# A change to a kernel

A Trainium2 kernel in Tile. Each change is traced through the code before it is run; then its result is given, and at the end why.

## The inputs

From the reference program:

~~~python
D_MODEL = 1024
BATCH = 1
SEQ = 512
DEPTH = 2
CONV_CH = 512
N_HEADS = 8
HEAD_DIM = 64
ATTN_CH = N_HEADS * HEAD_DIM
D_MIX = CONV_CH + ATTN_CH
D_IN = 2 * CONV_CH + 3 * ATTN_CH
CONV_K = 31
GRID_W = 64
WIN_R = 8
WIN_C = 16
Q_CB = 16
N_CB = GRID_W // Q_CB
BAND_C = Q_CB + WIN_C
D_FF = 2816
N_EXPERTS = 8
TOP_K = 2
D_FF_EXPERT = 3584
MOE_BLK = 128
N_DENSE = (DEPTH + 1) // 2
N_MOE = DEPTH // 2
D_PLE = 256
LN_EPS = 1e-5
DEEPNORM_ALPHA = (2.0 * DEPTH) ** 0.25
DEEPNORM_BETA = (8.0 * DEPTH) ** -0.25
kernel_name = "hybrid_conformer_natten_moe_deepnorm_encoder"
_drawn_inputs = setup_inputs
def setup_inputs(seed: int = 0) -> dict:
    key = jax.random.key(seed)
    ks = jax.random.split(key, 32)
    f32 = jnp.float32
    nrm = lambda k, shape, s: jax.random.normal(k, shape, f32) * s
    gain = lambda k, shape: 1.0 + 0.02 * jax.random.normal(k, shape, f32)
    return {
        "x": jax.random.normal(ks[0], (BATCH, SEQ, D_MODEL), f32),
        "p": jax.random.normal(ks[1], (DEPTH, BATCH, SEQ, D_PLE), f32),
        "ln_in_g": gain(ks[2], (D_MODEL,)),
        "ln_in_b": nrm(ks[3], (D_MODEL,), 0.02),
        "w_in": nrm(ks[4], (DEPTH, D_MODEL, D_IN), D_MODEL ** -0.5),
        "b_in": nrm(ks[5], (DEPTH, D_IN), 0.02),
        "conv_w": nrm(ks[6], (DEPTH, CONV_K, CONV_CH), CONV_K ** -0.5),
        "conv_b": nrm(ks[7], (DEPTH, CONV_CH), 0.02),
        "conv_ln_g": gain(ks[8], (DEPTH, CONV_CH)),
        "conv_ln_b": nrm(ks[9], (DEPTH, CONV_CH), 0.02),
        "rpb": nrm(ks[10], (DEPTH, N_HEADS, 2 * WIN_R - 1, 2 * WIN_C - 1), 0.02),
        "w_out": nrm(ks[11], (DEPTH, D_MIX, D_MODEL), D_MIX ** -0.5 * DEEPNORM_BETA),
        "b_out": nrm(ks[12], (DEPTH, D_MODEL), 0.02),
        "ln1_g": gain(ks[13], (DEPTH, D_MODEL)),
        "ln1_b": nrm(ks[14], (DEPTH, D_MODEL), 0.02),
        "ffn_w1": nrm(ks[15], (N_DENSE, D_MODEL, D_FF), D_MODEL ** -0.5),
        "ffn_w3": nrm(ks[16], (N_DENSE, D_MODEL, D_FF), D_MODEL ** -0.5),
        "ffn_w2": nrm(ks[17], (N_DENSE, D_FF, D_MODEL), D_FF ** -0.5 * DEEPNORM_BETA),
        "w_router": nrm(ks[18], (N_MOE, D_MODEL, N_EXPERTS), D_MODEL ** -0.5),
        "moe_w1": nrm(ks[19], (N_MOE, N_EXPERTS, D_MODEL, D_FF_EXPERT), D_MODEL ** -0.5),
        "moe_w3": nrm(ks[20], (N_MOE, N_EXPERTS, D_MODEL, D_FF_EXPERT), D_MODEL ** -0.5),
        "moe_w2": nrm(ks[21], (N_MOE, N_EXPERTS, D_FF_EXPERT, D_MODEL), D_FF_EXPERT ** -0.5 * DEEPNORM_BETA),
        "ple_w": nrm(ks[22], (DEPTH, D_PLE, D_MODEL), D_PLE ** -0.5 * DEEPNORM_BETA),
        "ple_gate_w": nrm(ks[23], (DEPTH, D_MODEL, D_MODEL), D_MODEL ** -0.5),
        "ple_gate_b": nrm(ks[24], (DEPTH, D_MODEL), 0.02),
        "ln2_g": gain(ks[25], (DEPTH, D_MODEL)),
        "ln2_b": nrm(ks[26], (DEPTH, D_MODEL), 0.02),
    }
def setup_inputs(seed=0):
    import zlib
    import numpy as np
    out = dict(_drawn_inputs(seed))
    spreads = {}
    factors = {'b_in': 6.306,
     'conv_b': 4.451,
     'conv_ln_g': 4.884,
     'conv_ln_b': 6.48,
     'rpb': 52.245,
     'ple_gate_b': 24.908,
     'b_out': 3.021}
    for name, (base, spread) in spreads.items():
        noise = np.random.default_rng([zlib.crc32(name.encode()), seed]).standard_normal(out[name].shape)
        drawn = base * np.exp(spread * noise) if base else spread * noise
        out[name] = __import__('jax').numpy.asarray(drawn.astype(out[name].dtype))
    for name, factor in factors.items():
        out[name] = (out[name] * factor).astype(out[name].dtype)
    return out
~~~

## The kernel

This version passes the check below. Parts that the changes do not touch are left out, as marked.

~~~python
from contextlib import ExitStack
import numpy as np
import concourse.bass as bass
import concourse.tile as tile
from concourse import mybir
from concourse._compat import with_exitstack
from concourse.masks import make_identity
F32 = mybir.dt.float32
F32R = mybir.dt.float32r
F16 = mybir.dt.float16
I32 = mybir.dt.int32
U32 = mybir.dt.uint32
AF = mybir.ActivationFunctionType
OP = mybir.AluOpType
AX = mybir.AxisListType
PSUM = bass.MemoryType.PSUM
DRAM = bass.MemoryType.DRAM
P = 128
T = 512
TB = T // P
D = 1024
KD = D // P
DEPTH = 2
CH = 512
CB = CH // P
NH = 8
KW = 31
GW = 64
ROWS = T // GW
QC = 16
BAND = 32
NCB = GW // QC
BAND0 = [min(max(j * QC - 8, 0), GW - BAND) for j in range(NCB)]
DFF = 2816
FB = DFF // P
DPLE = 256
NE = 8
FE = 3584
EPS = 1e-5
ALPHA = (2.0 * DEPTH) ** 0.25
NEG = -1.0e30
C_BIN, C_CW, C_CB, C_CG, C_CLB, C_L1G, C_L1B, C_L2G, C_L2B, C_N = 0, 20, 144, 148, 152, 156, 164, 172, 180, 188
RANKS = (0, 1, 2, 3, 7, 6, 5, 4)
LEVELS = (tuple(range(128, 513, 32)), (128, 160, 192, 256, 320, 384, 448, 512), (64, 128, 160, 192, 256, 352), (64, 128, 160, 192, 256),
          (64, 96, 128), (64, 96, 128, 160), (64, 96, 128, 160, 192), (64, 96, 128, 160, 192, 256))
NL = max(len(l) for l in LEVELS)
NB = max(len(l) for l in LEVELS[4:])
def _possible(p, a, b):
    low = LEVELS[p][a - 1] + 1 if a else 0
    low = max(low, LEVELS[4 + p][b - 1] + 1 if b else 0)
    if p == 0:
        low = max(low, 2 * T // NE)
    need = LEVELS[4 + p][b - 1] + 1 if b else 0
    return low <= LEVELS[p][a] and (p + 1) * low + (NE - 2 * p - 1) * need <= 2 * T and (p > 0 or low + (NE - 1) * LEVELS[p][a] >= 2 * T)
@with_exitstack
def encoder_kernel(ctx: ExitStack, tc: tile.TileContext, A: dict, out: bass.AP, dbg=None):
    nc = tc.nc
    dbg = dbg or {}
    stop = dbg.get("stop", "")
    const = ctx.enter_context(tc.tile_pool(name="const", bufs=1))
    small = ctx.enter_context(tc.tile_pool(name="small", bufs=4))
    res = ctx.enter_context(tc.tile_pool(name="res", bufs=1))
    wraw = ctx.enter_context(tc.tile_pool(name="wraw", bufs=3))
    mpool = ctx.enter_context(tc.tile_pool(name="mpool", bufs=2))
    psum = ctx.enter_context(tc.tile_pool(name="psum", bufs=6, space=PSUM))
    dram = ctx.enter_context(tc.tile_pool(name="dram", bufs=1, space=DRAM))
    def mm_tile(shape=None):
        return psum.tile(shape or [P, 512], F32, tag="mm", name="mm", bufs=6)
    def tp_tile(shape=None):
        return psum.tile(shape or [P, 4, P], F32, tag="tp", name="tp", bufs=2)
    R = [res.tile([P, D], F32, name=f"R{t}") for t in range(TB)]
    cols = const.tile([P, DEPTH * C_N + 16], F32, name="cols")
    nc.scalar.dma_start(cols, A["cols"])
    def load_x(tb):
        nc.sync.dma_start(R[tb], A["x"][0, tb * P:(tb + 1) * P, :])
    load_x(0)
    ident = const.tile([P, P], F32, name="ident")
    make_identity(nc, ident)
    onesm = const.tile([P, P], F32, name="onesm")
    nc.vector.memset(onesm, 1.0 / CH)
    neghalf = const.tile([P, 4], F32, name="neghalf")
    nc.gpsimd.memset(neghalf, -0.5)
    def col(i, base, k=0):
        c = i * C_N + base + k
        return cols[:, c:c + 1]
    def bcast_row(dst, row):
        n = row.shape[-1]
        nc.sync.dma_start(dst, bass.AP(tensor=row.tensor, offset=row.offset, ap=[[0, P], [1, n]]))
    def split(hi, lo, src, eng=None):
        nc.scalar.activation(hi, src, AF.Copy)
        (eng or nc.vector).tensor_tensor(lo, src, hi.bitcast(F32), op=OP.subtract)
    def mm3(o, lh, ll, rh, rl, start, stop):
        nc.tensor.matmul(o, lhsT=lh, rhs=rh, start=start, stop=False)
        nc.tensor.matmul(o, lhsT=lh, rhs=rl, start=False, stop=False)
        nc.tensor.matmul(o, lhsT=ll, rhs=rh, start=False, stop=stop)
    dense = ExitStack()
    whl = dense.enter_context(tc.tile_pool(name="whl", bufs=3))
    tpool = dense.enter_context(tc.tile_pool(name="tpool", bufs=2))
    def hunit():
        return tpool.tile([P, 2, 4, T], F32R, tag="T", name="T")
    def unit():
        return mpool.tile([P, 2, 4, T], F32R, tag="M", name="M")
    def kslice(w, r0, nk, c0, n):
        return w[r0:r0 + nk * P, c0:c0 + n].rearrange("(k p) c -> p k c", p=P)
    class Stream:
        def __init__(self):
            self.specs, self.ready = [], []
        def add(self, a, b, *pieces):
            self.specs.append((a, b, pieces))
        def issue(self, eng=None, hi_eng=None):
            if not self.specs:
                return
            hi, lo = whl.tile([P, 2048], F32R, tag="hi", name="hi"), whl.tile([P, 2048], F32R, tag="lo", name="lo")
            w, low = self.load(self.specs.pop(0), hi, lo, hi_eng)
            self.ready.append(w)
            if eng is False:
                return low
            low(eng)
        def load(self, spec, hi, lo, hi_eng=None):
            a, b, pieces = spec
            raw = wraw.tile([P, 2048], F32, tag="raw", name="raw")[:, :a * b].rearrange("p (a b) -> p a b", b=b)
# ... lines 122 to 127 left out
            else:
                hi_eng.tensor_copy(hi, raw)
            def low(eng=None, part=slice(None)):
                (eng or nc.vector).tensor_tensor(lo[:, part], raw[:, part], hi[:, part].bitcast(F32), op=OP.subtract)
            return (hi, lo), low
        def next(self):
            return self.ready.pop(0)
    st = Stream()
    FG = ((0, 8), (8, 8), (16, 6))
# ... lines 137 to 156 left out
    class LayerNorm:
        def __init__(self, work, gcol, bcol, hT, bufs=3, full=2):
            self.work, self.gcol, self.bcol, self.hT, self.xn, self.st, self.bufs, self.full = work, gcol, bcol, hT, {}, {}, bufs, full
        def stats(self, tb):
            x = R[tb]
            s6 = small.tile([P, 2, 6], F32, name="s6")
            for h in range(2):
                nc.vector.bn_stats(s6[:, h], x[:, h * 512:(h + 1) * 512])
            mv = small.tile([P, 2], F32, name="mv")
            nc.vector.bn_aggr(mv, s6)
            ve = small.tile([P, 1], F32, name="ve")
            nc.vector.tensor_scalar(ve, mv[:, 1:2], EPS, None, op0=OP.add)
            rs = small.tile([P, 1], F32, name="rs")
            nc.gpsimd.tensor_tensor(rs, ve, neghalf[:, :1], op=OP.pow)
            nm = small.tile([P, 1], F32, name="nmr")
            nc.gpsimd.tensor_scalar(nm, mv[:, 0:1], -1.0, rs, op0=OP.mult, op1=OP.mult)
            self.st[tb] = rs, nm
        def apply(self, tb):
            rs, nm = self.st.pop(tb)
            xn = self.work.tile([P, D], F32, name="xn", tag="w4k", bufs=self.bufs)
            nc.scalar.activation(xn, R[tb], AF.Identity, scale=rs, bias=nm)
            self.xn[tb] = xn
        def rows(self, g, b, extra=None):
            self.rg = self.work.tile([P, D], F32, name="rg", tag="rg", bufs=1)
            self.rb = self.work.tile([P, D], F32, name="rb", tag="rb", bufs=1)
            bcast_row(self.rg, g)
            bcast_row(self.rb, b)
            if extra is not None:
                bo = self.work.tile([P, D], F32, name="bo", tag="bo", bufs=1)
                bcast_row(bo, extra)
                nc.gpsimd.tensor_scalar(self.rg, self.rg, ALPHA, 0.0, op0=OP.mult, op1=OP.add)
                nc.gpsimd.tensor_scalar(self.rb, self.rb, ALPHA, 0.0, op0=OP.mult, op1=OP.add)
                nc.gpsimd.tensor_tensor(self.rb, self.rb, bo, op=OP.add)
        def update(self, tb):
            nc.gpsimd.tensor_tensor(R[tb], self.xn[tb], self.rg, op=OP.mult)
            nc.gpsimd.tensor_tensor(R[tb], R[tb], self.rb, op=OP.add)
        def turn(self, tb, nxt=None):
# ... lines 194 to 201 left out
            for h in range(2):
                full = self.work.tile([P, 4, P], F32, name="full", tag="w2k", bufs=self.full)
# ... lines 204 to 212 left out
    def tok_block(ps, tb, un, k0, nk, w, start, stop):
        uh, ul = un[:, 0], un[:, 1]
        ts = slice(tb * P, (tb + 1) * P)
        for k in range(nk):
            mm3(ps, uh[:, k0 + k, ts], ul[:, k0 + k, ts], w[0][:, k], w[1][:, k], start and k == 0, stop and k == nk - 1)
    def pair_chunks():
        a, b = st.next(), st.next()
        return a, b
    def half_blocks(hT, done, before={}, eng=None):
        pss = [mm_tile() for _ in range(TB)]
        for h in range(2):
# ... lines 224 to 233 left out
    def value_blocks(hT, w, within, after):
        pss = []
        for tb in range(TB):
            ps = mm_tile()
            for h in range(2):
                tok_block(ps, tb, hT[h], 0, 4, w[h], h == 0, h == 1)
                (after if h else within).get(tb, lambda: None)()
            pss.append(ps)
        return pss
    def proj_phase(i, hT, vps):
        with ExitStack() as es:
            ap = es.enter_context(tc.tile_pool(name=f"attn{i}", bufs=1))
            vd = dram.tile([T, CH], F32, name=f"vd{i}")
            vb = ap.tile([P, CH], F32, name="vb", tag="u", bufs=3)
            bcast_row(vb, A["b_in"][i, 2048:2560])
            for tb in range(TB):
                vt = ap.tile([P, CH], F32, name="vt", tag="w2k", bufs=4)
                nc.vector.tensor_tensor(vt, vps[tb], vb, op=OP.add)
                nc.sync.dma_start(vd[tb * P:(tb + 1) * P, :], vt)
            hbias = ap.tile([P, 8], F32, name="hbias")
            nc.vector.tensor_scalar(hbias, cols[:, i * C_N:i * C_N + 8], 0.5, None, op0=OP.mult)
            acc = [ap.tile([P, T], F32, name=f"acc{c}") for c in range(CB)]
            acc2 = ap.tile([P, T], F32, name="part3")
# ... lines 257 to 261 left out
            def load_v(hp):
                v = ap.tile([P, NCB, 2, P], F32, name="v", bufs=2)
                for j in range(NCB):
                    for ih in range(2):
                        src = vd[:, :].rearrange("(r c) n -> r c n", c=GW)[ih * 4:ih * 4 + 4, BAND0[j]:BAND0[j] + BAND, hp * P:(hp + 1) * P]
                        nc.sync.dma_start(v[:, j, ih], src)
                vb_hp[hp] = v
            class Tile:
                pass
            def load_bias(t):
                t.E = ap.tile([P, 2, 256], F32, name="E", bufs=2)
                nc.sync.dma_start(t.E, A["bias"][i, t.hp, t.j])
            def stage_a(t):
# ... lines 275 to 277 left out
                t.S = ap.tile([P, 2, 256], F32, name="S", bufs=3)
                mx = small.tile([P, 2], F32, name="mx")
                sm = small.tile([P, 2], F32, name="sm")
# ... lines 281 to 287 left out
                nm = small.tile([P, 2], F32, name="nm")
# ... lines 289 to 292 left out
            def stage_b(t):
                pt = tp_tile()
                for s in range(2):
                    for ih in range(2):
                        nc.tensor.transpose(pt[:, 2 * s + ih], t.S[:, s, ih * P:(ih + 1) * P], ident)
                t.pT = ap.tile([P, 4, P], F32, name="pT", bufs=2)
                nc.scalar.activation(t.pT, pt, AF.Copy)
                t.rc = small.tile([P, 2], F32, name="rc")
                nc.vector.reciprocal(t.rc, t.sm)
            def stage_c(t):
                po = mm_tile([P, 2, 64])
                for s in range(2):
                    for ih in range(2):
                        nc.tensor.matmul(po[:, s], lhsT=t.pT[:, 2 * s + ih], rhs=vb_hp[t.hp][:, t.j, ih, s * 64:(s + 1) * 64],
                                         start=ih == 0, stop=ih == 1)
                t.o = ap.tile([P, 2, 64], F32, name="o", bufs=2)
                nc.vector.tensor_tensor(t.o, po, t.rc[:, :, None].to_broadcast([P, 2, 64]), op=OP.mult)
            def stage_d(t):
                pt = tp_tile([P, P])
                nc.tensor.transpose(pt, t.o.rearrange("p a b -> p (a b)"), ident)
                pv = pt.rearrange("p (r c) -> p r c", c=QC)
                mh = ma_h[:, t.hp].rearrange("p (r c) -> p r c", c=GW)[:, :, t.j * QC:(t.j + 1) * QC]
                ml = ma_l[:, t.hp].rearrange("p (r c) -> p r c", c=GW)[:, :, t.j * QC:(t.j + 1) * QC]
                nc.scalar.activation(mh, pv, AF.Copy)
                nc.vector.tensor_tensor(ml, pv, mh.bitcast(F32), op=OP.subtract)
            def slot(main=None, light=False):
                for t in list(pipe):
                    t.age += 1
# ... lines 321 to 335 left out
                if ready:
# ... lines 337 to 340 left out
                    if ready:
                        load_bias(ready[0])
            def hblock(w, c0, evac):
                o = mm_tile()
                def half(h):
                    def f():
                        th, tl = hT[h][:, 0], hT[h][:, 1]
                        for q in range(4):
                            k = 4 * h + q
                            mm3(o, w[0][:, k, c0:c0 + P], w[1][:, k, c0:c0 + P], th[:, q], tl[:, q], k == 0, k == KD - 1)
                        if h:
                            evac(o)
                    return f
                for h in range(2):
                    slot(half(h), light=c0 == 0)
            def glu(cb):
                w = st.next()
                st.issue(nc.gpsimd)
                at = ap.tile([P, T], F32, name="at", tag="w2k", bufs=4)
                tg = ap.tile([P, T], F32, name="tg", tag="w2k", bufs=4)
                u = ap.tile([P, T + 30], F32, name="u", tag="u", bufs=3)
# ... lines 362 to 369 left out
                def tap_v(t):
                    nc.vector.scalar_tensor_tensor(out=y, in0=u[:, t:t + T], scalar=cw(t), in1=y, op0=OP.mult, op1=OP.add)
                def tap_p(t, y):
                    tm = ap.tile([P, T], F32, name="tm", tag="w2k", bufs=4)
                    nc.scalar.activation(tm, u[:, t:t + T], AF.Copy, scale=cw(t))
                    nc.gpsimd.tensor_tensor(y, y, tm, op=OP.add)
# ... lines 376 to 382 left out
            def qkproj(hp):
# ... lines 384 to 386 left out
                q = ap.tile([P, T], F32, name="q", bufs=1)
                k = ap.tile([P, T], F32, name="k", bufs=1)
# ... lines 389 to 404 left out
            def part(ch, tbs, hps):
                def f():
                    for tb in tbs:
                        if pso[ch][tb] is None:
                            pso[ch][tb] = mm_tile()
                        ts = slice(tb * P, (tb + 1) * P)
                        for hp in hps:
                            mm3(pso[ch][tb], ma_h[:, hp, ts], ma_l[:, hp, ts], wo[ch][0][:, hp], wo[ch][1][:, hp], hp == 0, False)
                return f
# ... lines 414 to 427 left out
            for cb in range(CB):
                nc.vector.tensor_tensor(acc[cb], acc[cb], pm, op=OP.subtract)
                sq = ap.tile([P, T], F32, name="sq", tag="w2k", bufs=4)
# ... lines 431 to 438 left out
            ve = small.tile([P, 4], F32, name="ve4")
            nc.vector.tensor_scalar(ve, pvr, EPS, None, op0=OP.add)
            rs = small.tile([P, 4], F32, name="rs4")
# ... lines 442 to 462 left out
            def attn_block(tb):
                part(1, (tb,), range(4))()
            def conv_block(tb):
                tok_block(pso[1][tb], tb, mixc, 0, 4, wc, False, True)
                add_res(1, tb, pso[1][tb])
        return attn_block, conv_block
    def add_res(ch, tb, ps):
        x = R[tb][:, ch * 512:(ch + 1) * 512]
        nc.vector.tensor_tensor(x, x, ps, op=OP.add)
    class Ple:
        def __init__(self, work, i, hT, bufs):
            self.work, self.i, self.hT = work, i, hT
            pr = work.tile([P, TB, DPLE], F32, name="pr", tag="w4k", bufs=bufs)
            nc.sync.dma_start(pr, A["p"][i, 0].rearrange("(t p) c -> p t c", p=P))
            self.u = work.tile([P, 2, 4, T], F32R, name="U", tag="U", bufs=1)
            self.pT, self.wp = self.u[:, :, 0:2], self.u[:, :, 2:4]
            for k in range(2):
                pt = tp_tile()
                for tb in range(TB):
                    nc.tensor.transpose(pt[:, tb], pr[:, tb, k * P:(k + 1) * P], ident)
                v = pt.rearrange("p a b -> p (a b)")
                nc.scalar.activation(self.pT[:, 0, k], v, AF.Copy)
                nc.vector.tensor_tensor(self.pT[:, 1, k], v, self.pT[:, 0, k].bitcast(F32), op=OP.subtract)
            self.gb = work.tile([P, D], F32, name="gb", tag="bo", bufs=1)
            bcast_row(self.gb, A["ple_gate_b"][i])
        def half(self, ch):
            raw = wraw.tile([P, 2048], F32, tag="raw", name="raw")[:, :1024].rearrange("p (a b) -> p a b", b=512)
            nc.sync.dma_start(raw, kslice(A["ple_w"][self.i], 0, 2, ch * 512, 512))
            split(self.wp[:, 0], self.wp[:, 1], raw)
        def emb(self, tb):
            ts = slice(tb * P, (tb + 1) * P)
            pp = mm_tile()
            for k in range(2):
                mm3(pp, self.pT[:, 0, k, ts], self.pT[:, 1, k, ts], self.wp[:, 0, k], self.wp[:, 1, k], k == 0, k == 1)
            self.pp[tb] = pp
        def done(self, ch):
            cs = slice(ch * 512, (ch + 1) * 512)
            self.pp = {}
            def f(tb, ps):
                if tb not in self.pp:
                    self.emb(tb)
                z = self.work.tile([P, 512], F32, name="z", tag="w2k", bufs=2)
                nc.vector.tensor_tensor(z, ps, self.gb[:, cs], op=OP.add)
                nc.scalar.activation(z, z, AF.Sigmoid)
                nc.vector.tensor_tensor(z, z, self.pp[tb], op=OP.mult)
                nc.vector.scalar_tensor_tensor(out=R[tb][:, cs], in0=R[tb][:, cs], scalar=ALPHA, in1=z, op0=OP.mult, op1=OP.add)
            return f
    def ffn(work, hT):
        for g, (f0, nf) in enumerate(FG):
            gs = [unit() for _ in range((nf + 3) // 4)]
            for f in range(f0, f0 + nf):
# ... lines 514 to 525 left out
                s1 = work.tile([P, T], F32, name="s1", tag="w2k", bufs=2)
# ... lines 527 to 530 left out
            for ch in range(2):
                if f0 == 16 and ch == 1:
                    break
                if f0 == 16:
                    u = work.tile([P, 2, 4, T], F32R, name="U", tag="U", bufs=1)
# ... lines 536 to 548 left out
        def block(tb):
            ps = mm_tile()
            tok_block(ps, tb, gs[0], 0, 4, w[0], True, False)
            tok_block(ps, tb, gs[1], 0, 2, w[1], False, True)
            add_res(1, tb, ps)
        return block, first
    def dump():
        for tb in range(TB):
            nc.sync.dma_start(out[tb * P:(tb + 1) * P, :], R[tb])
    slot = const.tile([P, TB, NE], F32, name="slot")
    gates = const.tile([P, TB, NE, 2], F16, name="gates")
    dest = const.tile([P, TB, 2], I32, name="dest")
    arm = const.tile([P, NE], I32, name="arm")
    first = const.tile([P, NE], I32, name="first")
    order = const.tile([P, NE], I32, name="order")
    ydram = dram.tile([4 * T, D], F32, name="ydram")
    WS, XS, GS = 1024.0, 16.0, 1024.0
    class Route:
        def __init__(self, rt):
            self.rt = rt
            self.iota8 = self.tile("iota8", NE)
            nc.gpsimd.iota(self.iota8, pattern=[[1, NE]], base=0, channel_multiplier=0, allow_small_or_imprecise_dtypes=True)
            self.before, self.ones = self.tile("before", P), self.tile("ones", P)
            nc.gpsimd.memset(self.before, 1.0)
            nc.gpsimd.affine_select(out=self.before, in_=self.before, pattern=[[1, P]], compare_op=OP.is_gt, fill=0.0, base=0, channel_multiplier=-1)
            nc.gpsimd.memset(self.ones, 1.0)
            self.wr = self.tile("wr", KD, NE)
            nc.sync.dma_start(self.wr.rearrange("p k e -> p (k e)"), A["router"])
            self.levels = self.tile("levels", 2 * NE * NL + NE)
            nc.sync.dma_start(self.levels, A["levels"])
        def tile(self, name, *shape):
            return self.rt.tile([P, *shape], F32, name=name)
        def choice(self, hT):
# ... lines 582 to 588 left out
            ls, v8, f8 = self.tile("ls", TB, NE), self.tile("v8", TB, 8), self.tile("f8", TB, 8)
            i8 = self.rt.tile([P, TB, 8], U32, name="i8")
# ... lines 591 to 595 left out
            self.oh = oh = self.tile("oh", TB, 2, NE)
            wide = [P, TB, 2, NE]
            nc.vector.tensor_tensor(oh, self.iota8[:, None, None, :].to_broadcast(wide), f8[:, :, :2, None].to_broadcast(wide), op=OP.is_equal)
            self.sel = self.tile("sel", TB, NE)
            nc.vector.tensor_tensor(self.sel, oh[:, :, 0], oh[:, :, 1], op=OP.add)
            ed, es = self.tile("ed", TB, 2), self.tile("es", TB, 1)
# ... lines 602 to 604 left out
        def places(self):
# ... lines 606 to 611 left out
            pos = self.tile("pos", TB + 1, NE)
            nc.vector.tensor_copy(pos, pp)
            cnt, pos = pos[:, TB], pos[:, :TB]
            key, oh8, rank = self.tile("key", NE), self.tile("oh8", NE, NE), self.tile("rank", NE)
# ... lines 616 to 620 left out
            pm = self.tile("pm", TB, NE, NE)
            def permute(dst, src, back=False):
                nc.vector.tensor_tensor(pm[:, 0], oh8.rearrange("p r e -> p e r") if back else oh8, across(src), op=OP.mult)
                nc.vector.tensor_reduce(dst, pm[:, 0], axis=AX.X, op=OP.add)
            def permute4(dst, src):
                wide = [P, TB, NE, NE]
                nc.vector.tensor_tensor(pm, oh8[:, None].to_broadcast(wide), src[:, :, None, :].to_broadcast(wide), op=OP.mult)
                nc.vector.tensor_reduce(dst, pm, axis=AX.X, op=OP.add)
            cr, orf = self.tile("cr", NE), self.tile("orf", NE)
# ... lines 630 to 632 left out
            gt, af, pad = self.tile("gt", NE, NL), self.tile("af", NE), self.tile("pad", NE)
            th, wd = (self.levels[:, q * NE * NL:(q + 1) * NE * NL].rearrange("p (e l) -> p e l", l=NL) for q in range(2))
            nc.vector.tensor_tensor(gt, cr[:, :, None].to_broadcast([P, NE, NL]), th, op=OP.is_gt)
            nc.vector.tensor_reduce(af, gt, axis=AX.X, op=OP.add)
            nc.vector.scalar_tensor_tensor(out=af[:, :4], in0=af[:, :4], scalar=float(NB), in1=af[:, 4:], op0=OP.mult, op1=OP.add)
            nc.vector.tensor_scalar(af[:, :4], af[:, :4], -float(NB + 1), None, op0=OP.add)
            nc.vector.tensor_copy(arm, af)
            sl = self.tile("sl", TB, NE)
            nc.vector.scalar_tensor_tensor(out=sl, in0=pos, scalar=1.0, in1=self.sel, op0=OP.add, op1=OP.mult)
            permute4(slot, sl)
            nc.vector.tensor_scalar(slot, slot, -1.0, None, op0=OP.add)
            er, g2 = self.tile("er", TB, 1), self.tile("g2", TB, 2, NE)
            nc.vector.tensor_reduce(self.es[:, :, 0], self.ed, axis=AX.X, op=OP.add)
            nc.vector.reciprocal(er, self.es)
            nc.vector.scalar_tensor_tensor(out=self.ed, in0=self.ed, scalar=GS, in1=er.to_broadcast([P, TB, 2]), op0=OP.mult, op1=OP.mult)
            nc.vector.tensor_tensor(g2, self.oh, self.ed[:, :, :, None].to_broadcast([P, TB, 2, NE]), op=OP.mult)
            nc.vector.tensor_tensor(sl, g2[:, :, 0], g2[:, :, 1], op=OP.add)
            gp = self.tile("gp", TB, NE)
# ... lines 651 to 655 left out
            start, base, df = self.tile("start", NE), self.tile("base", NE), self.tile("df", TB, 2)
# ... lines 657 to 665 left out
    def state16(un, tb):
        h16 = un.rearrange("p a b c -> p (a b c)").bitcast(F16).rearrange("p (s t d) -> p s t d", s=2, t=TB)
        hi, lo = h16[:, 0, tb], h16[:, 1, tb]
        nc.scalar.activation(hi, R[tb], AF.Copy, scale=XS)
        nc.vector.scalar_tensor_tensor(out=lo, in0=R[tb], scalar=XS, in1=hi, op0=OP.mult, op1=OP.subtract)
        return h16
    def moe(mo, h16):
        nf = FE // P
        iota = mo.tile([P, T], F16, name="iota")
        nc.gpsimd.iota(iota, pattern=[[1, T]], base=0, channel_multiplier=0, allow_small_or_imprecise_dtypes=True)
        more = unit().rearrange("p a b c -> p a (b c)").bitcast(F32)
        SP, POOL = mybir.EngineType.SP, mybir.EngineType.Pool
        class Expert:
            def __init__(self, r, n):
                self.r, self.n = r, n
            def specs(self):
                e = bass.ds(exps[self.r], 1)
                for f in range(nf):
                    yield KD, A["w13"][e, f]
                for d in range(4):
                    for q in range(4):
                        yield 7, A["w2"][e, 4 * d + q]
            def slots(self, S):
                n, self.S = self.n, S
                for tb in range(TB):
                    nc.vector.tensor_scalar(self.S[:, tb], iota[:, :n], slot[:, tb, self.r:self.r + 1], None, op0=OP.is_equal)
            def gather(self, X):
                n, S, self.X = self.n, self.S, X
                g = min(KD, 1 << ((512 // n).bit_length() - 1))
                for s in range(2):
                    for k0 in range(0, KD, g):
                        px = mm_tile([P, g, n])
                        for k in range(g):
                            for tb in range(TB):
                                nc.tensor.matmul(px[:, k], lhsT=h16[:, s, tb, (k0 + k) * P:(k0 + k + 1) * P], rhs=S[:, tb],
                                                 start=tb == 0, stop=tb == TB - 1)
                        if s == 0:
                            nc.scalar.activation(X[:, s, k0:k0 + g], px, AF.Copy)
                        else:
                            nc.vector.tensor_copy(X[:, s, k0:k0 + g], px)
            def weights(self):
                n = self.n
                self.gc = mo.tile([P, 4], F32, name="gc", bufs=4)
                pg = tp_tile([P, 4, 2])
                cuts = [(b, min(P, n - b)) for b in range(0, n, P)]
                for b, m in cuts:
                    for tb in range(TB):
                        nc.tensor.matmul(pg[:m, b // P], lhsT=self.S[:, tb, b:b + m], rhs=gates[:, tb, self.r], start=tb == 0, stop=tb == TB - 1)
                for b, m in cuts:
                    nc.vector.tensor_reduce(self.gc[:m, b // P:b // P + 1], pg[:m, b // P], axis=AX.X, op=OP.add)
            def mmf(self, o, w, k, c, x, start, stop):
                cs = slice(c * P, (c + 1) * P)
                nc.tensor.matmul(o, lhsT=w[0][:, k, cs], rhs=x[0], start=start, stop=False)
                nc.tensor.matmul(o, lhsT=w[0][:, k, cs], rhs=x[1], start=False, stop=False)
                nc.tensor.matmul(o, lhsT=w[1][:, k, cs], rhs=x[0], start=False, stop=stop)
            def step(self, j, w):
                n, X, G = self.n, self.X, self.G
                if j < nf:
                    ps = [mm_tile([P, n]) for _ in range(2)]
                    for c in range(2):
                        for k in range(KD):
                            self.mmf(ps[c], w, k, c, (X[:, 0, k], X[:, 1, k]), k == 0, k == KD - 1)
                    sil = mo.tile([P, T], F32, name="sil", bufs=2)[:, :n]
                    def gated():
                        nc.scalar.activation(sil, ps[0], AF.Silu, scale=1.0 / (WS * XS))
                        nc.vector.scalar_tensor_tensor(out=sil, in0=ps[1], scalar=1.0 / WS, in1=sil, op0=OP.mult, op1=OP.mult)
                    def after():
                        nc.scalar.activation(G[:, 0, j], sil, AF.Copy)
                        nc.gpsimd.tensor_tensor(G[:, 1, j], sil, G[:, 0, j], op=OP.subtract)
                    return [gated, after]
                d, q = divmod(j - nf, 4)
                if q == 0:
                    self.ps = [mm_tile([P, n]) for _ in range(2)]
                ps = self.ps
                for c in range(2):
                    for k in range(7):
                        f = 7 * q + k
                        self.mmf(ps[c], w, k, c, (G[:, 0, f], G[:, 1, f]), f == 0, f == nf - 1)
                if q < 3:
                    return []
                yT = []
                def after():
                    for c in range(2):
                        y = mo.tile([P, T], F32, name="yT", bufs=4)[:, :n]
                        nc.scalar.activation(y, ps[c], AF.Copy, scale=1.0 / (WS * XS * GS))
                        yT.append(y)
                def rows(b):
                    m = min(P, n - b)
                    pt = tp_tile([P, 256])
                    for c in range(2):
                        nc.tensor.transpose(pt[:m, c * P:(c + 1) * P], yT[c][:, b:b + m], ident)
                    Y = mo.tile([P, 256], F32, name="Y", bufs=4)
                    nc.vector.tensor_scalar(Y[:m], pt[:m], self.gc[:m, b // P:b // P + 1], None, op0=OP.mult)
                    eng, row = (nc.sync, rows_sp) if self.r % 4 == 3 and d == 3 else (nc.gpsimd, rowv)
                    eng.dma_start(ydram[bass.ds(row[self.r] + b, m), d * 256:(d + 1) * 256], Y[:m])
                return [after] + [lambda b=b: rows(b) for b in range(0, n, P)]
        def group(*xs):
            if not xs:
                return
            nt = sum(x.n for x in xs)
            todo, js = [], [list(x.specs()) for x in xs]
            for j in range(len(js[0])):
                for x, sp in zip(xs, js):
                    todo.append((x, j) + sp[j])
            ready, count = [], [0]
            def issue():
                if not todo:
                    return
                x, j, a, src = todo.pop(0)
                m = count[0] % 5
                count[0] += 1
                raw = (wraw.tile([P, 2048], F32, tag="raw", name="raw") if m < 3 else more[:, m - 3])[:, :a * 256]
                nc.sync.dma_start(raw, src.rearrange("e p n -> p (e n)"))
                hi = mo.tile([P, 2048], F16, name="whi", bufs=3)[:, :a * 256]
                lo = mo.tile([P, 2048], F16, name="wlo", bufs=3)[:, :a * 256]
                nc.scalar.activation(hi, raw, AF.Copy, scale=WS)
                nc.vector.scalar_tensor_tensor(out=lo, in0=raw, scalar=WS, in1=hi, op0=OP.mult, op1=OP.subtract)
                ready.append((x, j, [v.rearrange("p (a b) -> p a b", b=256) for v in (hi, lo)]))
            S = mo.tile([P, TB, nt], F16, name="S")
            b = 0
            for x in xs:
                x.slots(S[:, :, b:b + x.n])
                b += x.n
            issue()
            X = mo.tile([P, 2, KD, nt], F16, name="X")
            G = mo.tile([P, 2, nf, nt], F16, name="G")
            b = 0
            for x in xs:
                x.G = G[:, :, :, b:b + x.n]
                x.gather(X[:, :, :, b:b + x.n])
                b += x.n
            issue()
            for x in xs:
                x.weights()
            late = []
            while ready:
                issue()
                x, j, w = ready.pop(0)
                now = x.step(j, w)
                if late:
                    late.pop(0)()
                if now:
                    now.pop(0)()
                late += now
            for f in late:
                f()
        exps = [nc.values_load(order[0:1, r:r + 1], engines=[SP], min_val=0, max_val=NE - 1) for r in range(NE)]
        rowv = [nc.values_load(first[0:1, r:r + 1], engines=[POOL], min_val=0, max_val=3 * T) for r in range(NE)]
        rows_sp = {r: nc.values_load(first[0:1, r:r + 1], engines=[SP], min_val=0, max_val=3 * T) for r in (3, 7)}
        for p in range(4):
            v = nc.values_load(arm[0:1, p:p + 1], min_val=0, max_val=len(LEVELS[p]) * NB - 1)
            for i, _ in enumerate(tc.Switch(v, len(LEVELS[p]) * NB)):
                a, b = divmod(i, NB)
                if b < len(LEVELS[4 + p]) and _possible(p, a, b) and ("only" not in dbg or (p, a, b) in dbg["only"]):
                    group(Expert(p, LEVELS[p][a]), Expert(4 + p, LEVELS[4 + p][b]))
    def finish(work):
        gb = wraw.tile([P, 2048], F32, tag="raw", name="raw")
        gr, br = gb[:, :D], gb[:, D:]
        bcast_row(gr, A["ln2_g"][1])
        bcast_row(br, A["ln2_b"][1])
        for t2 in range(0, TB, 2):
            for s in range(2):
                for tb in (t2, t2 + 1):
                    nc.gpsimd.indirect_dma_start(out=R[tb], out_offset=None, in_=ydram[:, :],
                                                 in_offset=bass.IndirectOffsetOnAxis(ap=dest[:, tb, s:s + 1], axis=0), compute_op=OP.add)
        ln = LayerNorm(work, None, None, None, bufs=4)
        for tb in range(TB + 1):
            if tb < TB:
                ln.stats(tb)
                ln.apply(tb)
                if tb == 2:
                    nc.gpsimd.tensor_tensor(ln.xn[1], ln.xn[1], gr, op=OP.mult)
            if tb:
                x = ln.xn[tb - 1]
                if tb != 2:
                    nc.vector.tensor_tensor(x, x, gr, op=OP.mult)
                nc.vector.tensor_tensor(x, x, br, op=OP.add)
                nc.sync.dma_start(out[(tb - 1) * P:tb * P, :], x)
    dense.enter_context(tc.manual_schedule())
    hT = [hunit(), hunit()]
    with tc.tile_pool(name="ln0", bufs=1) as work:
# ... lines 847 to 850 left out
        low = st.issue(False, hi_eng=nc.vector)
# ... lines 852 to 859 left out
        def third():
            ln.stats(3)
            ln.turn(2, 3)
            ln.rows(A["ln_in_g"], A["ln_in_b"], A["b_out"][0])
        def rest():
            st.issue()
            for tb in range(TB):
                ln.update(tb)
        def second():
            ln.turn(1)
            ln.stats(2)
            ln.apply(2)
        vps = value_blocks(hT, pair_chunks(), {0: second, 1: third, 2: lambda: ln.turn(3)}, {2: rest, 3: st.issue})
    for i in range(DEPTH):
        moe_layer = i % 2 == 1
        attn_block, conv_block = proj_phase(i, hT, vps)
        with tc.tile_pool(name=f"mid{i}", bufs=1) as work:
# ... lines 877 to 902 left out
            def third():
                ln.turn(TB - 1)
                ple.emb(1)
            def placed(tb, ps):
                if moe_layer:
                    h16[0] = state16(h16[1], tb)
                done(tb, ps)
                if moe_layer and tb == 0:
                    rt.choice(hT)
                if moe_layer and tb == 2:
                    rt.places()
# ... lines 914 to 917 left out
            if i == 0:
                zero = work.tile([P, D], F32, name="xn", tag="w4k", bufs=4)
# ... lines 920 to 934 left out
                def rest():
                    ln.turn(TB - 1)
                    for tb in range(TB):
                        ln.update(tb)
                    st.issue()
# ... lines 940 to 948 left out
    with tc.manual_schedule():
        with tc.tile_pool(name="moe", bufs=1) as mo:
            moe(mo, h16[0])
        with tc.tile_pool(name="fin", bufs=1) as work:
            finish(work)
def _cols(x, n):
    return np.ascontiguousarray(x.reshape(n, P).T)
def _host(inputs):
# ... lines 957 to 969 left out
    a = {"cols": np.ascontiguousarray(np.concatenate(parts, axis=1)),
         "levels": np.tile(np.concatenate([levels.ravel(), np.array(RANKS, np.float32)]), (P, 1))}
# ... lines 972 to 998 left out
_RAW = ["x", "p", "ln_in_g", "ln_in_b", "w_in", "b_in", "w_out", "b_out", "ln1_g", "ln1_b", "ffn_w1", "ffn_w3", "ffn_w2",
        "ple_w", "ple_gate_w", "ple_gate_b", "ln2_g", "ln2_b"]
def kernel(**inputs):
# ... lines 1002 to 1006 left out
    aps = {n: nc.dram_tensor(f"in_{n}_dram", a.shape, mybir.dt.from_np(a.dtype), kind="ExternalInput").ap()
           for n, a in host.items()}
    o = nc.dram_tensor("out_0_dram", (1, T, D), F32, kind="ExternalOutput").ap()
# ... lines 1010 to 1014 left out
~~~

## The check

Each version is built for the chip and then run in the instruction-level simulator with its race detector on. The run must end, and the outputs must be finite and agree with the reference within bounds. A version can fail by a data race, a semaphore race, a deadlock, NaN or inf, wrong values, a read of memory that it has not written, or a refusal by the build. The simulator fills memory that was never written with NaN and refuses most reads of bytes that still belong to an earlier tile. Tile gives a tile its slot at its first write; tiles of one tag take their slots in the order in which the code first writes them, while other ready work may be reordered; a deadlock over slots is found when the kernel is built.

## Change 1, to the kernel above

~~~diff
--- before.py
+++ after.py
@@ -40,18 +40,23 @@
 ALPHA = (2.0 * DEPTH) ** 0.25
 NEG = -1.0e30
 C_BIN, C_CW, C_CB, C_CG, C_CLB, C_L1G, C_L1B, C_L2G, C_L2B, C_N = 0, 20, 144, 148, 152, 156, 164, 172, 180, 188
-RANKS = (0, 1, 2, 3, 7, 6, 5, 4)
-LEVELS = (tuple(range(128, 513, 32)), (128, 160, 192, 256, 320, 384, 448, 512), (64, 128, 160, 192, 256, 352), (64, 128, 160, 192, 256),
-          (64, 96, 128), (64, 96, 128, 160), (64, 96, 128, 160, 192), (64, 96, 128, 160, 192, 256))
+RANKS = (0, 1, 2, 7, 6, 5, 4, 3)
+LEVELS = ((128, 160, 192, 224, 256, 288, 320, 352, 384, 416, 448, 480, 512), (128, 160, 176, 192, 224, 256, 320, 384, 448, 512),
+          (64, 96, 128, 144, 160, 176, 192, 256, 352), (64, 96, 128), (64, 96, 128, 160), (64, 108, 136, 176), (64, 96, 128, 160, 208), (64, 96, 128, 160, 192, 256))
+NCH = 44
+UNITS = ((0, 3, 0, 15), (0, 4, 15, 28), (0, 5, 28, 44), (1, 6, 0, 44), (2, 7, 0, 44))
 NL = max(len(l) for l in LEVELS)
-NB = max(len(l) for l in LEVELS[4:])
-def _possible(p, a, b):
-    low = LEVELS[p][a - 1] + 1 if a else 0
-    low = max(low, LEVELS[4 + p][b - 1] + 1 if b else 0)
-    if p == 0:
-        low = max(low, 2 * T // NE)
-    need = LEVELS[4 + p][b - 1] + 1 if b else 0
-    return low <= LEVELS[p][a] and (p + 1) * low + (NE - 2 * p - 1) * need <= 2 * T and (p > 0 or low + (NE - 1) * LEVELS[p][a] >= 2 * T)
+NB = max(len(l) for l in LEVELS[3:])
+def _possible(u, a, b):
+    i, j = UNITS[u][:2]
+    la, lb = LEVELS[i], LEVELS[j]
+    i, j = RANKS[i], RANKS[j]
+    low_j = lb[b - 1] + 1 if b else 0
+    low_i = max(low_j, la[a - 1] + 1 if a else 0)
+    most = i * T + (j - i) * la[a] + (NE - j) * min(la[a], lb[b])
+    return low_i <= la[a] and (i + 1) * low_i + (j - i) * low_j <= 2 * T <= most
+NT = max(LEVELS[u[0]][a] + LEVELS[u[1]][b] for n, u in enumerate(UNITS) for a in range(len(LEVELS[u[0]])) for b in range(len(LEVELS[u[1]]))
+         if _possible(n, a, b))
 @with_exitstack
 def encoder_kernel(ctx: ExitStack, tc: tile.TileContext, A: dict, out: bass.AP, dbg=None):
     nc = tc.nc
@@ -634,8 +639,10 @@
             th, wd = (self.levels[:, q * NE * NL:(q + 1) * NE * NL].rearrange("p (e l) -> p e l", l=NL) for q in range(2))
             nc.vector.tensor_tensor(gt, cr[:, :, None].to_broadcast([P, NE, NL]), th, op=OP.is_gt)
             nc.vector.tensor_reduce(af, gt, axis=AX.X, op=OP.add)
-            nc.vector.scalar_tensor_tensor(out=af[:, :4], in0=af[:, :4], scalar=float(NB), in1=af[:, 4:], op0=OP.mult, op1=OP.add)
-            nc.vector.tensor_scalar(af[:, :4], af[:, :4], -float(NB + 1), None, op0=OP.add)
+            for u0, nu, i, ni in ((3, 3, 0, 1), (6, 2, 1, 2)):
+                nc.vector.scalar_tensor_tensor(out=af[:, u0:u0 + nu], in0=af[:, i:i + ni].to_broadcast([P, nu]), scalar=float(NB), in1=af[:, u0:u0 + nu],
+                                               op0=OP.mult, op1=OP.add)
+            nc.vector.tensor_scalar(af[:, 3:], af[:, 3:], -float(NB + 1), None, op0=OP.add)
             nc.vector.tensor_copy(arm, af)
             sl = self.tile("sl", TB, NE)
             nc.vector.scalar_tensor_tensor(out=sl, in0=pos, scalar=1.0, in1=self.sel, op0=OP.add, op1=OP.mult)
@@ -676,21 +683,17 @@
         more = unit().rearrange("p a b c -> p a (b c)").bitcast(F32)
         SP, POOL = mybir.EngineType.SP, mybir.EngineType.Pool
         class Expert:
-            def __init__(self, r, n):
+            def __init__(self, r, n, b, S):
                 self.r, self.n = r, n
+                self.S = S[:, :, :n]
+                self.X = X_all[:, 2 * KD * b:2 * KD * (b + n)].rearrange("p (s k n) -> p s k n", s=2, n=n)
+                self.G = G_all[:, 2 * nf * b:2 * nf * (b + n)].rearrange("p (s k n) -> p s k n", s=2, n=n)
+                self.gc = gcs[:, r]
             def specs(self):
                 e = bass.ds(exps[self.r], 1)
-                for f in range(nf):
-                    yield KD, A["w13"][e, f]
-                for d in range(4):
-                    for q in range(4):
-                        yield 7, A["w2"][e, 4 * d + q]
-            def slots(self, S):
-                n, self.S = self.n, S
-                for tb in range(TB):
-                    nc.vector.tensor_scalar(self.S[:, tb], iota[:, :n], slot[:, tb, self.r:self.r + 1], None, op0=OP.is_equal)
-            def gather(self, X):
-                n, S, self.X = self.n, self.S, X
+                return [(KD, A["w13"][e, f]) for f in range(nf)] + [(7, A["w2"][e, c]) for c in range(NCH - nf)]
+            def gather(self):
+                n, S, X = self.n, self.S, self.X
                 g = min(KD, 1 << ((512 // n).bit_length() - 1))
                 for s in range(2):
                     for k0 in range(0, KD, g):
@@ -705,7 +708,6 @@
                             nc.vector.tensor_copy(X[:, s, k0:k0 + g], px)
             def weights(self):
                 n = self.n
-                self.gc = mo.tile([P, 4], F32, name="gc", bufs=4)
                 pg = tp_tile([P, 4, 2])
                 cuts = [(b, min(P, n - b)) for b in range(0, n, P)]
                 for b, m in cuts:
@@ -746,7 +748,7 @@
                 yT = []
                 def after():
                     for c in range(2):
-                        y = mo.tile([P, T], F32, name="yT", bufs=4)[:, :n]
+                        y = mo.tile([P, 256 if self.r > 2 else T], F32, name="yT", tag="yT2" if self.r > 2 else "yT", bufs=2)[:, :n]
                         nc.scalar.activation(y, ps[c], AF.Copy, scale=1.0 / (WS * XS * GS))
                         yT.append(y)
                 def rows(b):
@@ -754,26 +756,33 @@
                     pt = tp_tile([P, 256])
                     for c in range(2):
                         nc.tensor.transpose(pt[:m, c * P:(c + 1) * P], yT[c][:, b:b + m], ident)
-                    Y = mo.tile([P, 256], F32, name="Y", bufs=4)
+                    Y = mo.tile([P, 256], F32, name="Y", bufs=3)
                     nc.vector.tensor_scalar(Y[:m], pt[:m], self.gc[:m, b // P:b // P + 1], None, op0=OP.mult)
-                    eng, row = (nc.sync, rows_sp) if self.r % 4 == 3 and d == 3 else (nc.gpsimd, rowv)
+                    eng, row = (nc.sync, rows_sp) if self.r in rows_sp and d == 3 else (nc.gpsimd, rowv)
                     eng.dma_start(ydram[bass.ds(row[self.r] + b, m), d * 256:(d + 1) * 256], Y[:m])
                 return [after] + [lambda b=b: rows(b) for b in range(0, n, P)]
-        def group(*xs):
-            if not xs:
-                return
-            nt = sum(x.n for x in xs)
-            todo, js = [], [list(x.specs()) for x in xs]
-            for j in range(len(js[0])):
-                for x, sp in zip(xs, js):
-                    todo.append((x, j) + sp[j])
+        def unit_of(xi, xj, c0, c1):
+            mine, other = range(c0, c1), list(range(NCH))
+            todo = []
+            for m, c in enumerate(mine):
+                if c1 - c0 == NCH:
+                    n = 1
+                else:
+                    n = NCH * m // (c1 - c0 - 1) - (NCH * (m - 1) // (c1 - c0 - 1) if m else 0)
+                    todo += [(xj, other.pop(0)) for _ in range(n)]
+                todo.append((xi, c))
+                if c1 - c0 == NCH:
+                    todo.append((xj, other.pop(0)))
+            specs = {x: x.specs() for x in (xi, xj)}
+            todo = [(x, c) + specs[x][c] for x, c in todo]
+            new = [xj] if c0 else [xi, xj]
             ready, count = [], [0]
             def issue():
                 if not todo:
                     return
                 x, j, a, src = todo.pop(0)
-                m = count[0] % 5
-                count[0] += 1
+                m = turn[0] % 5
+                turn[0] += 1
                 raw = (wraw.tile([P, 2048], F32, tag="raw", name="raw") if m < 3 else more[:, m - 3])[:, :a * 256]
                 nc.sync.dma_start(raw, src.rearrange("e p n -> p (e n)"))
                 hi = mo.tile([P, 2048], F16, name="whi", bufs=3)[:, :a * 256]
@@ -781,43 +790,48 @@
                 nc.scalar.activation(hi, raw, AF.Copy, scale=WS)
                 nc.vector.scalar_tensor_tensor(out=lo, in0=raw, scalar=WS, in1=hi, op0=OP.mult, op1=OP.subtract)
                 ready.append((x, j, [v.rearrange("p (a b) -> p a b", b=256) for v in (hi, lo)]))
-            S = mo.tile([P, TB, nt], F16, name="S")
-            b = 0
-            for x in xs:
-                x.slots(S[:, :, b:b + x.n])
-                b += x.n
             issue()
-            X = mo.tile([P, 2, KD, nt], F16, name="X")
-            G = mo.tile([P, 2, nf, nt], F16, name="G")
-            b = 0
-            for x in xs:
-                x.G = G[:, :, :, b:b + x.n]
-                x.gather(X[:, :, :, b:b + x.n])
-                b += x.n
+            if len(new) == 2:
+                xi.gather()
             issue()
-            for x in xs:
-                x.weights()
-            late = []
+            late = [[], []]
             while ready:
                 issue()
                 x, j, w = ready.pop(0)
+                if x is xj and j == 0:
+                    x.gather()
                 now = x.step(j, w)
-                if late:
-                    late.pop(0)()
+                if x in new:
+                    x.weights()
+                    new.remove(x)
+                for q in late:
+                    if q:
+                        q.pop(0)()
                 if now:
                     now.pop(0)()
-                late += now
-            for f in late:
+                late[j >= nf] += now
+            for f in late[0] + late[1]:
                 f()
+        turn = [0]
         exps = [nc.values_load(order[0:1, r:r + 1], engines=[SP], min_val=0, max_val=NE - 1) for r in range(NE)]
         rowv = [nc.values_load(first[0:1, r:r + 1], engines=[POOL], min_val=0, max_val=3 * T) for r in range(NE)]
-        rows_sp = {r: nc.values_load(first[0:1, r:r + 1], engines=[SP], min_val=0, max_val=3 * T) for r in (3, 7)}
-        for p in range(4):
-            v = nc.values_load(arm[0:1, p:p + 1], min_val=0, max_val=len(LEVELS[p]) * NB - 1)
-            for i, _ in enumerate(tc.Switch(v, len(LEVELS[p]) * NB)):
-                a, b = divmod(i, NB)
-                if b < len(LEVELS[4 + p]) and _possible(p, a, b) and ("only" not in dbg or (p, a, b) in dbg["only"]):
-                    group(Expert(p, LEVELS[p][a]), Expert(4 + p, LEVELS[4 + p][b]))
+        rows_sp = {r: nc.values_load(first[0:1, r:r + 1], engines=[SP], min_val=0, max_val=3 * T) for r in UNITS[-1][:2]}
+        X_all = mo.tile([P, 2 * KD * NT], F16, name="X")
+        G_all = mo.tile([P, 2 * nf * NT], F16, name="G")
+        gcs = mo.tile([P, NE, 4], F32, name="gcs")
+        for u, (i, j, c0, c1) in enumerate(UNITS):
+            li, lj = LEVELS[i], LEVELS[j]
+            S = mo.tile([P, TB, max(LEVELS[q][-1] + LEVELS[r][-1] for q, r, *_ in UNITS)], F16, name="S", bufs=1)
+            for r, b, n in ((i, 0, li[-1]), (j, li[-1], lj[-1]))[1 if c0 else 0:]:
+                for tb in range(TB):
+                    nc.vector.tensor_scalar(S[:, tb, b:b + n], iota[:, :n], slot[:, tb, r:r + 1], None, op0=OP.is_equal)
+            v = nc.values_load(arm[0:1, 3 + u:4 + u], min_val=0, max_val=len(li) * NB - 1)
+            start = turn[0]
+            for k, _ in enumerate(tc.Switch(v, len(li) * NB)):
+                a, b = divmod(k, NB)
+                if b < len(lj) and _possible(u, a, b) and ("only" not in dbg or (u, a, b) in dbg["only"]):
+                    turn[0] = start
+                    unit_of(Expert(i, li[a], 0, S), Expert(j, lj[b], li[a], S[:, :, li[-1]:]), c0, c1)
     def finish(work):
         gb = wraw.tile([P, 2048], F32, tag="raw", name="raw")
         gr, br = gb[:, :D], gb[:, D:]
~~~

### Trace

1. Hunks in order.
 - Constants: new `RANKS`, `LEVELS`, `NCH`, `UNITS`, `NB`, `_possible`, `NT`.
 - `places`: `af` is combined per unit into columns 3..7 and copied to `arm`.
 - `Expert`: views of `X_all`, `G_all`, `gcs` and S; `specs` becomes a list; `slots` and the `gc` tile go.
 - `after`/`rows`: tags yT and yT2 with 2 slots each, Y with 3, `rows_sp` keyed by `UNITS[-1][:2]`.
 - `group` becomes `unit_of`: a new order, late gathers and weights, two late queues.
 - Driver: `X_all`, `G_all`, `gcs` outside the switches, one S per unit, five switches.

2. Do the last levels hold every count? 1024 assignments over 8 experts: rank 7 holds at most 128 (level 128), rank 6 at most 146 (160), rank 5 at most 170 (176), rank 4 at most 204 (208), rank 3 at most 256 (256), rank 2 at most 341 (352), ranks 0 and 1 at most 512. `RANKS` gives positions 3..7 the ranks 7,6,5,4,3, which matches the order of `LEVELS`.

3. Can `_possible` drop an arm that is met? Its lower sum counts i+1 experts of at least `low_i` and j-i of at least `low_j`. Its upper sum counts i experts of T, j-i of `la[a]`, and the rest of `min(la[a], lb[b])`. Both are necessary conditions for a descending order with total `2 * T`, so no real arm is lost.

4. Arm arithmetic. NB = max(3,4,4,5,6) = 6 and NL stays 13. Column 3 becomes af0*6 + af3 - 7; with counts a+1 and b+1 that is 6a+b. `af[:, 0:1]` is broadcast to 3 columns for units 0..2, and `af[:, 1:3]` pairs with columns 6,7 for units 3,4. In0 lies outside out, and in1 is exactly out, so no partial overlap. The load reads `arm[0:1, 3 + u:4 + u]`, for units 0..2 maximum 13*6-1 = 77 with 78 cases. How `_host` fills the level table is left out; the printed slices by NL and NE still have the old size.

5. Schedule of unit 0, with 15 xi chunks: m=0 adds no xj and (xi,0); m=1 adds 44//14 = 3 xj; m=14 brings the total to 44. Unit 1 divides by 12, unit 2 by 15, and both end at 44. Units 3 and 4 alternate. Every `other.pop(0)` therefore has an element. Expert 0's chunks are 0..14, 15..27, 28..43; nf = 28, so all its down chunks fall in unit 2 and chunk 28 (q=0) sets `self.ps` on that unit's object.

6. Does state survive between units? xi always has offset 0 and width `la[a]`, and af0 is the same in three arms, so the X and G views coincide. X is gathered in unit 0 (`if len(new) == 2`), G slices 0..14 and 15..27 are written in units 0 and 1, since the late closures are flushed at the end. `gcs[:, 0]` is written by unit 0's `weights`. xj starts at `li[a]`, beyond xi's region. A buffer first written inside a case is not new: `more` is made outside and filled only by DMAs in the cases.

7. S. Width is max of 640, 672, 688, 720, 608 = 720. In units 1 and 2 only columns from 512 are written. Who reads the first 512 there? xi calls neither `gather` nor `weights`, because new is `[xj]`. xj's view `S[:, :, li[-1]:]` begins exactly where its writes begin.

8. NT: unit 2 with 512 and 108 gives 481 + 5*65 = 806 ≤ 1024, sum 620; 480 with 136 gives 449 + 5*109 = 994, sum 616; 512 with 136 needs 1026 and is excluded. Units 0, 1 and 4 reach 608. NT is 620. X and G take 144*620 = 89280 bytes and S 5760, together 95040. The old widest pair is 608 (512+96), so 152*608 = 92416. Growth 2624; yT falls from 8192 to 6144 and Y from 4096 to 3072, a saving of 3072. The gate columns remain four small slots' worth. The pool does not grow.

9. yT slots: can an `after` precede the rows that read the old pair? The tight case is unit 2. xj chunk 31 (q=3) leaves 2 rows (n up to 176); xi chunk 39 follows immediately, pops 1 and adds 4, leaving 5. Next are xj 32, 33, 34, xi 40, xj 35: five pops, and the pop in the loop stands before `now.pop(0)()`. At xj 35 the old yT2 rows are already gone. xi's next q=3 is about 16 iterations later. In units 3 and 4 at most 6 rows face 8 iterations. The count closes.

10. G order: with consecutive xj chunks, step 28 is emitted before the `after` of chunk 27. It reads slices f = 0..6 only; slice 27 is read at q=3. Late queue 0 never exceeds one closure, so two sil slots suffice.

11. PSUM. xi holds two mm tiles over four of its chunks, xj holds two in its down phase, two of six remain. Gather groups: n=108 gives g=4, 432 columns; n=136, 144 and 176 give g=2; n=208 gives 416, n=224 gives 448. All stay within the 512 fp32 columns the Trainium skill's PSUM page allows per bank. Held tiles come from a free pool, so later tiles need not wait for xi's pair.

12. Odd cuts: 136 leaves m=8, 144 leaves 16, 208 leaves 80. Every operand starts at partition 0, and each accumulation opens with `start=tb == 0`. That page says `first_mm` clears the bits of the bank in the written quadrants; each group ends before the next opens, so no partial sum is lost.

13. Weight chunks: two issues before the loop and one per trip keep three ready, the whi/wlo depth; tile t+2 waits on step t-1, already emitted. `turn[0] = start` makes all cases begin alike. In place of the removed gc tile, `weights` follows the first step of each new expert, long before its first `rows`.

14. Queues for Y: positions 2 and 7, the last unit, use SP for d=3, and `rows_sp` loads exactly those. The start rows depend partly on left-out lines in `places`; their width table follows the same levels.

15. No fault was found. The riskiest access is unit 2's read of expert 0's G and `gcs` from earlier switches; `self.G = G_all[:, 2 * nf * b:2 * nf * (b + n)]` with b = 0 and a common a closes it. The remaining doubt lies in the builder's handling of five switches with long-lived tiles. The forecast is a pass.

Verdict before the run: it passes the check (chance of passing: 80 in 100).

### Result

The version passed the check.

## Why change 1 passed

A near version deadlocked:

~~~text
DeadlockException: Deadlock detected!
Tile sil_310073 (needed by I-310080, InstActivation from kernel.py::732) is waiting for a slot of tag 'sil' (without tag= or offset=, a tile's tag is its name) of pool 'moe' (bufs=2); all of that tag's slots are held by sil_309943, sil_310008.
If the tiles on a line above must be live at the same time, raise bufs= for their tag or give some of them another tag.
  line 1023, in kernel: with tile.TileContext(nc) as tc:
~~~

From that version to this one:

~~~diff
--- before.py
+++ after.py
@@ -795,5 +795,5 @@
                 xi.gather()
             issue()
-            late = []
+            late = [[], []]
             while ready:
                 issue()
@@ -805,10 +805,11 @@
                     x.weights()
                     new.remove(x)
-                if late:
-                    late.pop(0)()
+                for q in late:
+                    if q:
+                        q.pop(0)()
                 if now:
                     now.pop(0)()
-                late += now
-            for f in late:
+                late[j >= nf] += now
+            for f in late[0] + late[1]:
                 f()
         turn = [0]
~~~

The easiest place to break was the two-slot tag `sil`. A gate/up step returns `[gated, after]`. `gated` writes `sil`, and the slot is free only once `after` has been emitted, because `after` holds the last reads of it.

The near version kept every closure in one list, `late = []`, and popped one per trip. Unit 2 shows why that fails; its position in the message is likely, since the message names the tag, the tiles and the instruction but no unit. There expert 0 is in its down chunks while the other expert is still in gate/up chunks. At chunk 31 (q = 3), n = 512 appends four rows. The next chunks are the partner's 8, 9 and 10. Chunk 8 pops row 1 and queues its `after` behind three rows. Chunk 9 pops row 2. Chunk 10 pops row 3 and then writes a third `sil` while both earlier `after`s still wait behind the last row. The message says this: `sil_310073` waits, and both slots are held by `sil_309943` and `sil_310008`.

In this version `late[j >= nf] += now` keeps rows out of `late[0]`, and `for q in late:` pops both lists each trip. The previous `after` therefore always precedes the next `gated`. The rule is the message's: all of the tag's slots are held. It is a build-time deadlock, so nothing reaches a chip.

The trace in hindsight. The forecast was right. Step 10 decided it: "Late queue 0 never exceeds one closure, so two sil slots suffice". Recounted, this holds, because each trip pops `late[0]` before a gate/up step adds its one `after`. Step 9 covers the other list. After the partner's chunk 31 leaves 2 rows and expert 0's chunk 39 takes one and adds 4, the 5 left face five pops before the partner's chunk 35 writes new yT2 tiles.



Steps 4 and 14 rested partly on left-out lines: the level table in `_host` and the start rows in `places`. The pass settles these for the checked inputs, along with step 15's doubt about five switches with long-lived tiles.

To carry over. When a change interleaves two experts in different phases and defers their closures, check for each small-`bufs` tag that the closure releasing a slot cannot queue behind unrelated deferred work before that tag's next writes.
